# A change to a kernel

A Trainium2 kernel in raw Bass. Each change is traced through the code before it is run; then its result is given, and at the end why.

## The inputs

From the reference program:

~~~python
D_MODEL = 1024
BATCH = 1
SEQ = 512
DEPTH = 2
DEC_BATCH = 8
DEC_SEQ = 4
PAST_LEN = 4096
PAGE_SIZE = 128
POOL_WIDTH = 256
POOL_WINDOWS = (2, 4, 8, 16)
POOL_GROUPS = 4
POOL_GROUP_DIM = POOL_WIDTH // POOL_GROUPS
POOL_HIST = max(POOL_WINDOWS) - 1
CONV_WIDTH = 256
CONV_K = 31
CONV_HIST = CONV_K - 1
N_HEADS = 8
QK_NOPE = 64
QK_ROPE = 32
V_HEAD = 64
Q_LORA = 192
KV_LORA = 128
ROPE_BASE = 10000.0
Q_BLOCK = 128
SCONV_WIDTH = 256
SCONV_K = 3
SCONV_HIST = SCONV_K - 1
N_BRANCH = 4
IN_COLS = POOL_WIDTH + 2 * CONV_WIDTH + Q_LORA + KV_LORA + QK_ROPE + 3 * SCONV_WIDTH + N_BRANCH * D_MODEL
N_GROUPS = 4
EXPERTS_PER_GROUP = 4
N_EXPERTS = N_GROUPS * EXPERTS_PER_GROUP
TOP_K = 2
D_FF_EXPERT = 256
ALPHA = (2 * DEPTH) ** 0.25
BETA = (8 * DEPTH) ** -0.25
LN_EPS = 1e-5
RMS_EPS = 1e-6
kernel_name = 'hybrid_pool_conv_mla_shortconv_hmoe_step'
~~~

The reference program's inputs, by name, type and shape:

~~~text
x_prompt: float32 [1, 512, 1024]
x_sample: float32 [8, 4, 1024]
cache_ckv: float32 [2, 320, 128, 128]
cache_krope: float32 [2, 320, 128, 32]
state_pool: float32 [2, 8, 15, 256]
state_conv: float32 [2, 8, 30, 256]
state_sconv: float32 [2, 8, 2, 256]
page_table: int32 [8, 32]
ln1_g: float32 [2, 1024]
ln1_b: float32 [2, 1024]
ln2_g: float32 [2, 1024]
ln2_b: float32 [2, 1024]
w_in: float32 [2, 1024, 5984]
pool_w: float32 [2, 4, 64, 64]
pool_scale: float32 [2, 256]
conv_w: float32 [2, 31, 256]
conv_b: float32 [2, 256]
conv_ln_g: float32 [2, 256]
conv_ln_b: float32 [2, 256]
q_norm_g: float32 [2, 192]
kv_norm_g: float32 [2, 128]
w_uq: float32 [2, 192, 768]
w_uk: float32 [2, 128, 8, 64]
w_uv: float32 [2, 128, 8, 64]
sconv_w: float32 [2, 3, 256]
p_pool: float32 [2, 256, 1024]
p_conv: float32 [2, 256, 1024]
p_attn: float32 [2, 512, 1024]
p_sconv: float32 [2, 256, 1024]
w_o: float32 [2, 1024, 1024]
router_g: float32 [2, 1024, 4]
router_g_b: float32 [2, 4]
router_e: float32 [2, 1024, 16]
router_e_b: float32 [2, 16]
exp_w_gate: float32 [2, 16, 1024, 256]
exp_w_up: float32 [2, 16, 1024, 256]
exp_w_down: float32 [2, 16, 256, 1024]
~~~

## The kernel

This version passes the check below. Parts that the changes do not touch are left out, as marked.

~~~python
from contextlib import ExitStack
import concourse.bass as bass
from concourse import mybir
ALU = mybir.AluOpType
ACT = mybir.ActivationFunctionType
AX = mybir.AxisListType
F32 = mybir.dt.float32
I32 = mybir.dt.int32
P = 128
D = 1024
KD = D // P
SEQ = 512
# ... lines 13 to 23 left out
NH, NOPE, ROPE, VH = 8, 64, 32, 64
# ... lines 25 to 49 left out
def due(k, sem, n):
    return sem, k.base.get(sem.num, 0) + n
# ... lines 52 to 54 left out
    def step(self, ins):
        ins.then_inc(self.sem, 1)
        self.n += 1
# ... lines 58 to 63 left out
def slot(k, pos, tiles, width):
    return k.ring[:, pos % SLOTS, 0:tiles * width].rearrange("p (k n) -> p k n", k=tiles)
def fill(k, sp, pos, tiles, width, src):
    before = [p for p in range(pos) if p not in POS_SKIP]
# ... lines 68 to 70 left out
    sp.dma_start(slot(k, pos, tiles, width), src).then_inc(k.w_in[pos % SLOTS], 16)
# ... lines 72 to 93 left out
def load_start(k):
    nc = k.nc
    @nc_block(nc)
    def _(block):
# ... lines 98 to 106 left out
        def _(act):
            act.dma_start(k.ident[:], k.d["c_ident"]).then_inc(k.z_out, 16)
# ... lines 109 to 114 left out
            act.dma_start(k.pages[:], pt.broadcast_to([P, DB * NPAGE])).then_inc(k.s_const, 16)
# ... lines 116 to 144 left out
        def _(pe):
            pe.wait_ge(*due(k, k.z_out, 16))
            for u in range(8):
                pe.wait_ge(*due(k, k.s_x[u // 2], 16))
                for j in range(4):
                    f = 4 * (u % 2) + j
                    t = nc.tensor.transpose(k.ps[:, u, j * P:(j + 1) * P], k.xin[:, u // 2, f * P:(f + 1) * P], k.ident[:])
                t.then_inc(k.s_xt, 1)
            pe.wait_ge(*due(k, k.s_x[4], 32))
            for h in range(2):
                pe.wait_ge(*due(k, k.s_xc, h + 1))
                for f in range(KD):
                    t = nc.tensor.transpose(k.ps[:, h, f * HS:(f + 1) * HS], k.xins[0:HS, h, f * P:(f + 1) * P],
                                            k.ident[0:HS, 0:HS])
# ... lines 159 to 181 left out
def first_index(k, dve):
    nc = k.nc
    dve.wait_ge(*due(k, k.s_const, 16 * 10))
    for q in range(8):
        pages = k.pages[:].rearrange("p (n q) -> p n q", q=8)[:, :, q]
        mine = k.pick[:, q:q + 1].broadcast_to([P, DB * LOADS])
# ... lines 188 to 210 left out
    for name, at, n in ROWS:
        queue.dma_start(k.prow[at:at + n, :], d[name][one].rearrange("a (c p) -> (a c) p", p=P)).then_inc(k.s_prm, 16)
    for at, lo, n, out in ((40, 0, P, 0), (41, P, QL - P, 0), (41, 0, 2 * P - QL, QL - P)):
# ... lines 214 to 225 left out
def project(k, l, n2):
    nc, d, ps = k.nc, k.d, k.ps
    @nc_block(nc)
    def _(block):
        @block.sync
        def _(sp):
# ... lines 232 to 237 left out
            for t, r in ((0, P), (1, QL - P)):
                src = d["w_uq"][one, t * P:t * P + r, :].rearrange("a p (h n) -> p (a h) n", h=NH)
                sp.dma_start(k.wuqn[0:r, t].rearrange("p (h n) -> p h n", h=NH), src[:, :, 0:NOPE]).then_inc(k.s_prm2, 16)
                sp.dma_start(k.wuqr[0:r, t].rearrange("p (h n) -> p h n", h=NH), src[:, :, NOPE:NOPE + ROPE]).then_inc(k.s_prm2, 16)
# ... lines 242 to 248 left out
            sp.dma_start(k.rbias[:, 0:NG], d["router_g_b"][one].broadcast_to([P, NG])).then_inc(k.s_prm2, 16)
            sp.dma_start(k.rbias[:, NG:NG + NE], d["router_e_b"][one].broadcast_to([P, NE])).then_inc(k.s_prm2, 16)
# ... lines 251 to 320 left out
        def _(pe):
            pe.wait_ge(*due(k, k.s_prm, 16 * 14))
            nc.tensor.transpose(ps[:, 0, 272:315], k.prow[0:43, :], k.ident[0:43, 0:43])
            for c in range(2):
                nc.tensor.transpose(ps[:, 0, 315 + c * TAPS:315 + (c + 1) * TAPS], k.crow[0:TAPS, c * P:(c + 1) * P], k.ident[0:TAPS, 0:TAPS])
            pe.wait_ge(*due(k, k.s_hist, 64))
            for c in range(2):
                nc.tensor.transpose(ps[:, 0, c * 120:(c + 1) * 120], k.hpool[0:120, c * P:(c + 1) * P], k.ident[0:120, 0:120])
                nc.tensor.transpose(ps[:, 0, 240 + c * 16:256 + c * 16], k.hsc[0:16, c * P:(c + 1) * P], k.ident[0:16, 0:16])
                for g in range(2):
                    t = nc.tensor.transpose(ps[:, 1, c * 240 + g * 120:c * 240 + (g + 1) * 120],
                                            k.hconv[0:120, g, c * P:(c + 1) * P], k.ident[0:120, 0:120])
# ... lines 333 to 352 left out
            for c in range(2):
                for s, (src, hist) in enumerate(((k.up_p, POOLH), (k.glu_p, CONVH))):
                    t = nc.tensor.transpose(ps[0:hist, 2, s * 256 + c * P:s * 256 + (c + 1) * P], src[:, c, SEQ:SEQ + hist], k.ident[:])
# ... lines 356 to 358 left out
                t = nc.tensor.transpose(ps[0:SCH, 3, c * P:(c + 1) * P], k.v_p[:, c, SEQ:SEQ + SCH], k.ident[:])
            t.then_inc(k.a_mm, 1)
            pe.wait_ge(*due(k, k.a_evac, 15))
            for s in range(2):
                for h in range(2):
                    for c in range(2):
                        t = nc.tensor.transpose(ps[0:HS, 4 + s, h * 256 + c * P:h * 256 + (c + 1) * P], k.kcat[:, s, c, h, :], k.ident[:])
            t.then_inc(k.a_mm, 1)
            pe.wait_ge(*due(k, k.a_evac, 16))
            for h in range(2):
                for c in range(2):
                    t = nc.tensor.transpose(ps[0:HS, 6, h * 256 + c * P:h * 256 + (c + 1) * P], k.kcat[:, 2, c, h, :], k.ident[:])
# ... lines 371 to 443 left out
def load_cache(k, pool, s, which=range(4)):
# ... lines 445 to 447 left out
        at = bass.IndirectOffsetOnAxis(ap=k.idx[:, row:row + 1], axis=0)
# ... lines 449 to 457 left out
def attend(k, l):
    nc, d, ps = k.nc, k.d, k.ps
    TURNS = 4 * 4
    S, T, O = 0, 4, 6
# ... lines 462 to 465 left out
    def width(i):
        return (i // 4 + 1) * P
    @nc_block(nc)
    def _(block):
# ... lines 470 to 489 left out
        def _(pool):
# ... lines 491 to 499 left out
            for g in range(2):
                keys = prompt(k.krp[NOPE:HEADK])[:, None].broadcast_to([ROPE, 4, 2, HP])
                nc.gpsimd.tensor_copy(k.k96[NOPE:HEADK, 4 * g:4 * g + 4].rearrange("p n (h t) -> p n h t", h=2), keys).then_inc(k.b_kk, 1)
            pool.wait_ge(*due(k, k.b_kk, 2))
# ... lines 504 to 508 left out
        def _(act):
            s = nc.scalar
            def take(name):
                act.wait_ge(*due(k, k.b_mm, B_AT[name] + 1))
# ... lines 513 to 549 left out
            taken(s.copy(k.vh[:, 2:4], bank("vv1")))
# ... lines 551 to 553 left out
            for i in range(TURNS + 2):
                if i < TURNS:
# ... lines 556 to 558 left out
                    for e in range(2):
                        s.activation(k.prob[:, i % 3, e, 0:width(i)], ps[:, S + 2 * (i % 2) + e, 0:width(i)], ACT.Exp, bias=k.nm[:, i, e:e + 1],
                                     scale=k.rqp[:, i // 4:i // 4 + 1], accum_out=k.sm[:, i, e:e + 1]).then_inc(k.c_exp, 1)
                j = i - 2
                if j >= 0:
                    if j >= 1:
                        act.wait_ge(*due(k, k.c_v, j))
                    for e in range(2):
                        act.wait_ge(*due(k, k.c_t, 2 * j + e + 1))
                        s.copy(k.probT[:, e, 0:width(j)], ps[:, T + e, 0:width(j)]).then_inc(k.c_pt, 1)
        @block.vector
        def _(dve):
            ch = Chain(k, dve, k.b_chD)
            v = nc.vector
            def take(name):
                dve.wait_ge(*due(k, k.b_mm, B_AT[name] + 1))
# ... lines 575 to 593 left out
            ch.step(v.reciprocal(k.rq[:], k.rq[:]))
# ... lines 595 to 598 left out
            ch.step(v.reciprocal(k.rk[:], k.rk[:]))
# ... lines 600 to 602 left out
            ch.step(v.reciprocal(k.rc[:], k.rc[:]))
            ch.settle()
            for c in range(2):
                ch.step(v.tensor_tensor(k.yc[:, c], k.yc[:, c], k.rc[:], ALU.mult))
            ch.settle()
            v.tensor_copy(k.stat[:, 1:2], k.eps[:, 0:1]).then_inc(k.b_z, 1)
            for t in range(2):
                take(f"qr{t}")
                taken(v.tensor_copy(k.qr[:, t], both(f"qr{t}")))
            for t in range(2):
                take(f"rot{t}")
                taken(v.tensor_tensor((k.t1, k.t2)[t][:], both(f"rot{t}"), flat(k.sin), ALU.mult))
                dve.wait_ge(*due(k, k.b_D, b_taken("D", B_AT[f"qr{t}"] + 1)))
                ch.step(v.tensor_tensor(k.qr[:, t], k.qr[:, t], flat(k.cos), ALU.mult))
            take("ql")
            taken(v.tensor_tensor(k.qs.rearrange("p b (n t) -> p b n t", t=DS), bank("ql")[:, 0, 0:NH * 32].rearrange("p (n b t) -> p b n t", n=NH, t=DS),
                                  k.rq[:, 4:36].rearrange("p (b t) -> p b t", t=DS)[:, :, None, :].broadcast_to([P, DB, NH, DS]), ALU.mult))
            ch.settle()
            dve.wait_ge(*due(k, k.b_D, b_taken("D", B_AT["rot1"] + 1)))
            for t in range(2):
                turned = (k.t1, k.t2)[t]
                ch.step(v.tensor_tensor(k.qrs[:, t], k.qr[:, t, :, HP:HN], turned[:, :, HP:HN], ALU.add))
                for j in range(4):
                    r = slice(32 * j, 32 * j + 32)
                    i = v.tensor_tensor(prompt(k.q96[NOPE:HEADK, 4 * t + j]), prompt(k.qr[r, t]), prompt(turned[r]), ALU.add)
                    if j < 3:
                        ch.step(i)
                    else:
                        i.then_inc(k.b_qr, 1)
            ch.settle()
            take("vv0")
            taken(v.tensor_copy(k.vh[:, 0:2], bank("vv0")))
            take("krn")
            v.tensor_copy(k.krn[:], bank("krn")[:, 0, 0:128].rearrange("p (i n) -> p i n", i=4)).then_inc(k.b_kr, 1)
            taken(v.tensor_copy(k.krs[0:HS], bank("krn")[0:HS, 1, 0:64].rearrange("p (i n) -> p i n", i=2)))
            take("qdr")
            dve.wait_ge(*due(k, k.b_zero, 1))
            for j in range(4):
                r = slice(32 * j, 32 * j + 32)
                src = bank("qdr")[r, 0, 0:256].rearrange("p (n h b t) -> p h b n t", n=NH, h=2, b=4)[:, :, j]
# ... lines 643 to 660 stand in the diff
                dve.wait_ge(*due(k, k.c_s, i + 1))
                s = ps[:, S + 2 * (i % 2):S + 2 * (i % 2) + 2, :]
                ch.step(v.tensor_tensor(s[:, :, w - P:w], s[:, :, w - P:w], k.cmask[:, None, :].broadcast_to([P, 2, P]), ALU.add))
                ch.settle()
# ... lines 665 to 676 stand in the diff
            m = nc.tensor
            def buffer(name):
                u = B_AT[name]
                if u >= 4:
                    engine = B_UNITS[u - 4][-1]
                    pe.wait_ge(*due(k, k.b_A if engine == "A" else k.b_D, b_taken(engine, u - 3)))
            def made(ins):
                ins.then_inc(k.b_mm, 1)
            def halves(name, terms):
                buffer(name)
                for h in range(2):
                    for n, (w, x) in enumerate(terms):
                        i = m.matmul(bank(name)[:, h, 0:HN], w, x[:, h], start=(n == 0), stop=(n == len(terms) - 1))
                made(i)
            def queries(i):
                halves(f"qn{i}", [(k.wuqn[:, t, i * P:(i + 1) * P], k.qa[:, t]) for t in range(2)])
            pe.wait_ge(*due(k, k.s_prm2, 16 * 14))
            halves("krr", [(k.sel[:, 2 * P:3 * P], k.qa[:, 1])])
            halves("kro", [(k.rotrep[:], k.qa[:, 1])])
            buffer("qss")
            for i in range(4):
                for t in range(2):
                    m.matmul(bank("qss")[:, 0, i:i + 1], columns(k.sqq[:, t], i // 2, i % 2), k.ones[:, 0:1], start=(t == 0), stop=(t == 1))
            for t in range(2):
                i = m.matmul(bank("qss")[:, 1, 0:32], k.ones[:], k.sqq[:, t, :, HP:HN], start=(t == 0), stop=(t == 1))
            made(i)
            halves("kss", [(k.ones[:], k.sqk[:])])
            halves("cmean", [(k.ones[:], k.y[:, c]) for c in range(2)])
            buffer("wuk")
            for i in range(4):
                t = m.transpose(bank("wuk")[:, 0, i * P:(i + 1) * P], k.wuk[:, i * P:(i + 1) * P], k.ident[:])
            made(t)
            queries(0)
            queries(1)
            pe.wait_ge(*due(k, k.b_sq, 1))
            halves("cvar", [(k.ones[:], k.sqc[:, c]) for c in range(2)])
            queries(2)
# ... lines 714 to 721 left out
            for h in range(NH):
# ... lines 723 to 730 left out
                    t = m.matmul(bank(f"kn{i}")[:, h, 0:HP], k.wuk[:, i * P:(i + 1) * P], k.ckvT[:, h, 0:HP], start=True, stop=True)
                made(t)
            for i in range(2):
                buffer(f"vv{i}")
                for h in range(2):
                    t = m.matmul(bank(f"vv{i}")[:, h, :], columns(k.ckvT, i, h), k.wuv[:], start=True, stop=True)
                made(t)
            buffer("ckvn")
            for i in range(4):
                m.transpose(bank("ckvn")[:, 0, i * P:(i + 1) * P], columns(k.ckvT, i // 2, i % 2), k.ident[:])
            for h in range(2):
                t = m.transpose(bank("ckvn")[0:HS, 1, h * P:(h + 1) * P], k.ckvT[:, h, HP:HN], k.ident[:])
            made(t)
            buffer("krn")
            pe.wait_ge(*due(k, k.b_kr, 1))
            for i in range(4):
                m.transpose(bank("krn")[:, 0, i * 32:(i + 1) * 32], columns(k.krp[0:32], i // 2, i % 2), k.ident[0:32, 0:32])
            for h in range(2):
                t = m.transpose(bank("krn")[0:HS, 1, h * 32:(h + 1) * 32], k.krp[0:32, h, HP:HN], k.ident[0:32, 0:32])
            made(t)
            buffer("qdr")
            pe.wait_ge(*due(k, k.b_qr, 2))
            for h in range(NH):
                t = m.matmul(bank("qdr")[:, 0, h * 32:(h + 1) * 32], k.sel[:, (h % 4) * P:(h % 4 + 1) * P], k.qrs[:, h // 4], start=True, stop=True)
            made(t)
            pe.wait_ge(*due(k, k.b_A, b_taken("A", len(B_UNITS))))
            pe.wait_ge(*due(k, k.b_D, b_taken("D", len(B_UNITS))))
            pe.wait_ge(*due(k, k.b_kk, 2))
            def scores(i):
                qb, pair = i // 4, i % 4
                if i >= 2:
                    pe.wait_ge(*due(k, k.c_exp, 2 * (i - 1)))
                for e in range(2):
                    t = m.matmul(ps[:, S + 2 * (i % 2) + e, 0:width(i)], columns(k.q96[0:HEADK, 2 * pair + e], qb // 2, qb % 2),
                                 k.k96[0:HEADK, 2 * pair + e, 0:width(i)], start=True, stop=True)
                t.then_inc(k.c_s, 1)
            def values(j):
                qb, pair = j // 4, j % 4
# ... lines 769 to 793 stand in the diff
                if 0 <= i - 3:
# ... lines 795 to 803 stand in the diff
    def quadrant(b):
        return slice(32 * b, 32 * b + 32)
    @nc_block(nc)
    def _(block):
        @block.sync
        def _(sp):
            for x in k.prompt_sems:
                sp.sem_clear(x)
            sp.wait_ge(*due(k, k.d_pv, 2 * (STEPS - BUFS) + 2))
            fill_branch(k, l, sp, 0, 0)
        @block.gpsimd
        def _(pool):
            def line_up(u):
                s, g = u // 2, u % 2
                if g == 0:
                    for b in range(4):
                        pool.wait_ge(*due(k, k.c_inr[(s % BUFS) * 4 + b], 16 * (s // BUFS + 1)))
                if u >= 2:
                    pool.wait_ge(*due(k, k.d_krt, u - 1))
                nc.gpsimd.tensor_copy(k.krl[:, g].rearrange("p j (b c) -> p b j c", b=4),
                                      k.ckr[:, s % BUFS, :, g * P:(g + 1) * P].rearrange("p b (j c) -> p b j c", c=ROPE)).then_inc(k.d_krl, 1)
            for u in range(4):
                line_up(u)
            for s in range(BUFS, STEPS):
                line_up(2 * s - 2)
                pool.wait_ge(*due(k, k.d_pv, 2 * (s - BUFS) + 2))
                load_cache(k, pool, s, range(0, 2))
                line_up(2 * s - 1)
                pool.wait_ge(*due(k, k.d_pv, 2 * (s - BUFS) + 3))
                load_cache(k, pool, s, range(2, 4))
            line_up(UNITS - 2)
            line_up(UNITS - 1)
        @block.tensor
        def _(pe):
            m = nc.tensor
            def turn(u):
                s, g = u // 2, u % 2
                if u >= 1:
                    pe.wait_ge(*due(k, k.d_krc, u))
                pe.wait_ge(*due(k, k.d_krl, u + 1))
                for j in range(4):
                    t = m.transpose(ps[:, KR, j * P:(j + 1) * P], k.krl[:, g, j, :], k.ident[:])
                t.then_inc(k.d_krt, 1)
                for b in range(4):
# ... lines 848 to 851 left out
                    for j in range(4):
                        t = m.transpose(ps[:, b % 2, j * P:(j + 1) * P], k.ckv[:, s % BUFS, b, (4 * g + j) * P:(4 * g + j + 1) * P], k.ident[:])
                    t.then_inc(k.d_kt, 1)
            def scores(u):
# ... lines 856 to 859 left out
                m.matmul(ps[:, S + u % 2, :], k.qbd[:, half, :], k.krT[:, u % 2, :], start=True, stop=False, skip_group_check=True)
                pe.wait_ge(*due(k, k.d_kcA, 2 * u + 2))
                pe.wait_ge(*due(k, k.d_kcD, 2 * u + 2))
                for b in range(4):
                    t = m.matmul(ps[quadrant(b), S + u % 2, :], k.qs[:, 4 * half + b, :], k.kT[:, u % 2, b, :], start=False, stop=True, skip_group_check=True)
                t.then_inc(k.d_s, 1)
            def turn_probs(u):
# ... lines 867 to 869 left out
                for j in range(4):
                    t = m.transpose(ps[:, PT, j * P:(j + 1) * P], k.prob2[:, u % 2, j * P:(j + 1) * P], k.ident[:])
                t.then_inc(k.d_pt, 1)
            def values(u):
# ... lines 874 to 876 left out
                for j in range(4):
                    for b in range(4):
                        t = m.matmul(ps[quadrant(b), V, 0:P], k.pT[:, u % 2, j, quadrant(b)], k.ckv[:, s % BUFS, b, (4 * g + j) * P:(4 * g + j + 1) * P],
                                     start=(j == 0), stop=(j == 3), skip_group_check=True)
                t.then_inc(k.d_pv, 1)
            def finish(h):
                pe.wait_ge(*due(k, k.d_fin, h + 1))
                m.transpose(ps[:, MISC, 0:P], k.outs[:, h, :], k.ident[:]).then_inc(k.d_ft, 1)
            m.transpose(ps[:, MISC, 32:32 + HS], k.nmask[0:HS, 0:4].rearrange("p b q -> p (b q)"), k.ident[0:HS, 0:HS])
            for h in range(2):
                for b in range(4):
                    out = ps[quadrant(b), MISC, h * HS:(h + 1) * HS]
                    m.matmul(out, k.qs[:, 4 * h + b, :], k.ckvT[:, h, HP:HN], start=True, stop=False, skip_group_check=True)
                    t = m.matmul(out, k.qbd[:, h, quadrant(b)], k.krnew[:, h, :], start=False, stop=True, skip_group_check=True)
# ... lines 891 to 893 left out
            for h in range(2):
                t = m.transpose(ps[0:HS, MISC, 2 * P + h * P:2 * P + (h + 1) * P], k.pn[:, h, :], k.ident[:])
            t.then_inc(k.d_pnt, 1)
            pe.wait_ge(*due(k, k.d_pnc, 1))
            for h in range(2):
                for b in range(4):
                    t = m.matmul(ps[quadrant(b), V, h * P:(h + 1) * P], k.pnT[0:HS, h, quadrant(b)], k.ckvs[0:HS, h, :], start=True, stop=True, skip_group_check=True)
# ... lines 901 to 940 left out
        def _(dve):
# ... lines 942 to 967 left out
            def gather_values(u):
# ... lines 969 to 973 left out
                if i == STEPS - 1:
                    ch.settle()
                    ch.step(v.reciprocal(k.sums[:, h, 0:1], k.sums[:, h, 0:1]))
# ... lines 977 to 979 left out
            def finish(h):
                dve.wait_ge(*due(k, k.d_ft, h + 1))
                v.tensor_copy(k.lat[:, :, h, :].rearrange("p n (b t) -> p b n t", t=DS),
                              ps[:, MISC, 0:P].rearrange("p (b n t) -> p b n t", b=4, n=NH)).then_inc(k.d_lat, 1)
# ... lines 984 to 1010 left out
def merge(k, l):
    nc, d, ps = k.nc, k.d, k.ps
# ... lines 1013 to 1030 left out
    def _(block):
# ... lines 1032 to 1038 left out
        def _(pe):
            m = nc.tensor
            def product(out, w, x, first):
                for f in range(H):
                    t = m.matmul(out, w[:, f, :], x[:, f, :], start=(first and f == 0), stop=(f == H - 1), skip_group_check=True)
# ... lines 1044 to 1052 left out
            for i in range(4):
                for e in range(2):
                    t = m.matmul(ps[64 * e:64 * e + 64, 7, i * 32:(i + 1) * 32], k.wuv[:, (2 * i + e) * VH:(2 * i + e + 1) * VH], k.lat[:, 2 * i + e],
                                 start=True, stop=True, skip_group_check=True)
# ... lines 1057 to 1208 left out
def norm_shift(dve, v, k, ch, s, i, r):
    dve.wait_ge(*due(k, s.sd, i + 1))
    ch.step(v.reciprocal(k.rn[0:r, i, 0:1], k.rn[0:r, i, 0:1]))
    ch.settle()
    v.scalar_tensor_tensor(k.rn[0:r, i, 1:2], k.mv[0:r, i, 0:1], -1.0, k.rn[0:r, i, 0:1], ALU.mult, ALU.mult).then_inc(s.rs, 1)
# ... lines 1214 to 1216 left out
def norm_apply(act, nc, k, s, i, r, out=None):
    x = k.x1[0:r, i, :]
    act.wait_ge(*due(k, s.rs, i + 1))
    nc.scalar.activation(x if out is None else out, x, ACT.Identity, scale=k.rn[0:r, i, 0:1], bias=k.rn[0:r, i, 1:2]).then_inc(s.z, 1)
def experts(k, l, n1, n2):
    nc, d, ps = k.nc, k.d, k.ps
# ... lines 1223 to 1231 left out
        at = set_of(g) * WSET
# ... lines 1233 to 1240 left out
    def _(block):
        @block.sync
        def _(sp):
# ... lines 1244 to 1249 left out
            if l:
                for n, name in enumerate(("ln2_g", "ln2_b")):
                    sp.dma_start(k.lnq[:, n, :], d[name][bass.ds(l - 1, 1)].broadcast_to([P, D])).then_inc(k.m_ln2, 16)
            for n, name in enumerate(("ln1_g", "ln1_b")):
                sp.dma_start(k.lnp[:, n, :], d[name][one].broadcast_to([P, D])).then_inc(k.m_ln, 16)
# ... lines 1255 to 1283 left out
            if last:
                sp.wait_ge(*due(k, k.m_dn, max(place(g) for g in USES if set_of(g) == WSETS) + 1))
                for n, name in enumerate(("ln2_g", "ln2_b")):
                    sp.dma_start(k.lnp[:, n, :], d[name][one].broadcast_to([P, D])).then_inc(k.m_ln2, 16)
# ... lines 1288 to 1372 left out
        def _(pe):
            m = nc.tensor
            def mix(i):
# ... lines 1376 to 1378 left out
                for f in range(KD):
# ... lines 1380 to 1384 left out
                    else:
                        for q in range(4):
                            t = m.matmul(ps[r * q:r * q + r, 2 * (i % 2), 0:256], merged[:, f, c:c + r], w[:, f % 2, 256 * q:256 * q + 256],
                                         start=(f == 0), stop=(f == KD - 1), skip_group_check=True)
                t.then_inc(k.m_wo, 1)
            def turn1(i):
# ... lines 1391 to 1394 left out
                for f in range(KD):
                    t = m.transpose(ps[:, 4 + f // 4, (f % 4) * P:(f % 4) * P + r], k.xg[0:r, i % 2, f * P:(f + 1) * P], k.ident[0:r, 0:r])
# ... lines 1397 to 1419 left out
            def keep_warm(n):
                for _ in range(n):
                    m.matmul(ps[:, 3, :], k.ident[:], k.sel[:], start=True, stop=True)
# ... lines 1423 to 1437 left out
            def turn(t):
# ... lines 1439 to 1442 left out
                for f in range(KD):
                    i = m.transpose(ps[:, 4 + f // 4, (f % 4) * P:(f % 4 + 1) * P], x[:, f, :], k.ident[:])
# ... lines 1445 to 1450 left out
            def gate_up(t):
# ... lines 1452 to 1458 left out
                for f in range(KD):
                    for r, g in parts(ORDER[t]):
                        i = m.matmul(ps[r, 6 + t % 2, :], k.xgT[:, t % 2, f, r], gate_up_of(g)[:, f], start=(f == 0), stop=(f == KD - 1),
                                     skip_group_check=True)
                i.then_inc(k.m_gu, 1)
            def turn_h(t):
# ... lines 1465 to 1467 left out
                for j in range(2):
                    i = m.transpose(ps[:, 2, j * P:(j + 1) * P], k.h[:, t % 2, j * P:(j + 1) * P], k.ident[:])
                i.then_inc(k.m_ht, 1)
            def down(t):
# ... lines 1472 to 1477 left out
                for j in range(2):
                    for half in range(2):
                        for r, g in parts(ORDER[t]):
                            i = m.matmul(ps[r, half, :], k.hT[:, t % 2, j, r], down_of(g)[:, j, 512 * half:512 * half + 512], start=(j == 0), stop=(j == 1),
                                         skip_group_check=True)
# ... lines 1483 to 1494 left out
            for i, (c, r) in enumerate([] if last else TOKENS):
# ... lines 1496 to 1498 left out
                for f in range(KD):
                    t = m.transpose(ps[:, 4 + 2 * (i % 2) + f // 4, (f % 4) * P:(f % 4) * P + r], k.x1[0:r, i, f * P:(f + 1) * P], k.ident[0:r, 0:r])
# ... lines 1501 to 1573 left out
        def _(dve):
            v = nc.vector
            ch = Chain(k, dve, k.m_chain)
            def step(ins):
                ch.step(ins)
                ch.settle()
            step(v.memset(k.lg[:], 0.0))
            T20 = [P, KD, NG + NE]
            step(v.tensor_tensor(k.rb[:], k.router[:], k.prm[:, 3 * KD:4 * KD, None].broadcast_to(T20), ALU.mult))
            v.tensor_reduce(k.brow[:], k.rb.rearrange("p f c -> p c f"), AX.X, ALU.add).then_inc(k.m_gr, 1)
            step(v.tensor_tensor(k.router[:], k.router[:], k.prm[:, 2 * KD:3 * KD, None].broadcast_to(T20), ALU.mult))
# ... lines 1585 to 1605 left out
            def spread(t, shape):
                return t[:, :, None].broadcast_to(shape)
            T5, T80 = [P, 5, 4], [P, 5, NE]
            dve.wait_ge(*due(k, k.m_lg, 5))
            ch.step(v.tensor_tensor(k.lg[:, 0:4], ps[:, 6, 0:80].rearrange("p (i c) -> p i c", c=20),
                                    k.rbias[:, None, :].broadcast_to([P, 4, 20]), ALU.add))
# ... lines 1612 to 1616 left out
            step(v.tensor_tensor(k.g1[:], k.g1[:], k.rank[:, None, :].broadcast_to(T5), ALU.mult))
# ... lines 1618 to 1620 left out
            step(v.tensor_tensor(k.far.rearrange("p i (g j) -> p i g j", g=NG), el, k.g1[:, :, :, None].broadcast_to([P, 5, NG, EPG]), ALU.mult))
            ch.step(v.tensor_reduce(k.es[:], k.far.rearrange("p i (g j) -> p i j g", g=NG), AX.X, ALU.add))
            step(v.tensor_tensor(k.g1[:], k.g1[:], spread(k.valid, T5), ALU.mult))
            def first(best, hot, n):
                step(v.tensor_reduce(best, k.es[:], AX.X, ALU.max))
                step(v.tensor_tensor(hot[:], k.es[:], spread(best, T5), ALU.is_equal))
                step(v.tensor_tensor(hot[:], hot[:], k.rank[:, None, :].broadcast_to(T5), ALU.mult))
# ... lines 1628 to 1630 left out
                ch.step(v.tensor_tensor(out, k.g1[:, :, :, None].broadcast_to([P, 5, NG, EPG]),
                                        hot[:, :, None, :].broadcast_to([P, 5, NG, EPG]), ALU.mult))
# ... lines 1633 to 1644 left out
            step(v.reciprocal(k.gw[:], k.gw[:]))
            dve.wait_ge(*due(k, k.m_ra, 2))
            step(v.tensor_scalar(b1, k.e2[:], 1.0, None, ALU.add))
            step(v.reciprocal(b1, b1))
# ... lines 1649 to 1656 left out
            step(v.tensor_tensor(k.over[:], k.over[:], k.bits[:, 2:3].broadcast_to([P, NE]), ALU.logical_shift_right))
# ... lines 1658 to 1661 left out
            step(v.scalar_tensor_tensor(k.far[:], pos, float(CAP), k.off[:, None, :].broadcast_to(T80), ALU.is_ge, ALU.mult))
            step(v.tensor_tensor(k.addr[:], pos, k.far[:], ALU.add))
            step(v.tensor_tensor(k.addr[:], k.addr[:], k.first_e[:, None, :].broadcast_to(T80), ALU.add))
            flat_hot = k.hot.rearrange("p n i e -> p n (i e)")
            step(v.tensor_tensor(flat_hot, flat_hot, k.addr.rearrange("p i e -> p (i e)")[:, None, :].broadcast_to([P, 2, 5 * NE]), ALU.mult))
            step(v.tensor_reduce(k.slotf[:], k.hot[:], AX.X, ALU.add))
            step(v.tensor_copy(k.sloti[:], k.slotf[:]))
            ch.step(v.tensor_tensor(k.tile_i[:], k.sloti[:], k.bits[:, None, 0:1].broadcast_to([P, 2, 5]), ALU.logical_shift_right))
            step(v.tensor_tensor(k.sloti[:], k.sloti[:], k.bits[:, None, 1:2].broadcast_to([P, 2, 5]), ALU.bitwise_and))
            tile = k.tile_i.rearrange("p n i -> p (n i)")
            step(v.tensor_tensor(k.into[:], k.iota_t[:, None, :].broadcast_to([P, 10, TILES]), tile[:, :, None].broadcast_to([P, 10, TILES]), ALU.is_equal))
            ch.step(v.tensor_tensor(k.sent.rearrange("p n i c t -> p (n i) c t"), k.into[:, :, None, :].broadcast_to([P, 10, 3, TILES]),
                                    k.meta.rearrange("p n i c -> p (n i) c")[:, :, :, None].broadcast_to([P, 10, 3, TILES]), ALU.mult))
            for n in range(2):
                ch.settle()
                v.tensor_tensor(k.here[:, n], k.iota_p[:, None, :].broadcast_to([P, 5, P]),
                                k.sloti[:, n, :, None].broadcast_to([P, 5, P]), ALU.is_equal).then_inc(k.m_slot, 1)
            step(v.tensor_tensor(k.cmp[:], k.iota_u[:, :, None].broadcast_to([P, MORE, NE]), a[:, None, 8:8 + NE].broadcast_to([P, MORE, NE]), ALU.is_ge))
# ... lines 1680 to 1750 left out
def build(nc, dram):
# ... lines 1752 to 1754 left out
    with ExitStack() as ctx:
# ... lines 1756 to 1758 left out
        k.ps = ctx.enter_context(nc.psum_tensor("ps", [P, 8, 512], F32))
# ... lines 1760 to 1762 left out
        space = sb("space", [P, STREAM + ARENA])
        stream, arena = space[:, 0:STREAM], space[:, STREAM:STREAM + ARENA]
        k.ring = stream[:, 0:SLOTS * SLOT].rearrange("p (s n) -> p s n", s=SLOTS)
        k.ident, k.ones, k.rot = sb("ident", [P, P]), sb("ones", [P, P]), sb("rot", [P, P])
        k.rotrep, k.sel = sb("rotrep", [P, P]), sb("sel", [P, 4 * P])
        k.cos, k.sin, k.pcnt = sb("cos", [P, N]), sb("sin", [P, N]), sb("pcnt", [P, 2, 2, HN])
        k.cmask, k.nmask = sb("cmask", [P, P]), sb("nmask", [HS, DB, 32])
        k.row, k.pages, k.idx = sb("row", [P, 1 + 4 + 8]), sb("pages", [P, DB * NPAGE], I32), sb("idx", [P, DB * LOADS], I32)
        k.idxf, k.idxt, k.pick = sb("idxf", [P, DB * LOADS]), sb("idxt", [P, DB * LOADS]), k.row[:, 5:13]
        k.rank = k.row[:, 1:5]
        k.eps, k.par = sb("eps", [P, 2]), sb("par", [P, 44 + 2 * TAPS])
        k.prm, taps = k.par[:, 0:43], k.par[:, 43:43 + 2 * TAPS].rearrange("p (c t) -> p c t", c=2)
        k.cw, k.sw = taps[:, :, 0:CONVK], taps[:, :, CONVK:TAPS]
        k.fifth = sb("fifth", [P, 4352])
        k.wuqn = k.fifth[:, 0:1024].rearrange("p (t n) -> p t n", t=2)
        k.wuqr = k.fifth[:, 1024:1536].rearrange("p (t n) -> p t n", t=2)
        k.wuk = k.fifth[:, 1536:2048]
        k.tail = k.fifth[0:CONVH, 2048:2816].rearrange("p (s n) -> p s n", s=3)
        k.stail = k.fifth[0:HS, 2816:4352].rearrange("p (s h n) -> p s h n", s=3, h=2)
        k.wuv, k.poolw = sb("wuv", [P, NH * VH]), sb("poolw", [P, 2, P])
        k.router, k.rbias = sb("router", [P, KD, NG + NE]), sb("rbias", [P, NG + NE])
        k.stat = sb("stat", [P, 2])
        at = 0
        def take(*shape):
            nonlocal at
            size = 1
            for x in shape:
                size *= x
            assert at + size <= ARENA, (at, shape)
            t = arena[:, at:at + size]
            at += size
            if len(shape) == 1:
                return t
            names = "abcd"[:len(shape)]
            return t.rearrange(f"p ({' '.join(names)}) -> p {' '.join(names)}", **dict(zip(names, shape)))
        k.xin, k.xins = take(4, D), take(2, D)
        at = 0
        k.pooled, k.y, k.dd = take(2, 2, HN), take(2, 2, HN), take(2, 2, HN)
        k.ckvT, k.ckvn, k.ckvs, k.krn, k.krs = take(2, HN), take(4, P), take(2, P), take(4, 32), take(2, 32)
        k.aa, k.bb, k.yc = k.pooled, k.y, k.y
        shared = at
# ... lines 1804 to 1811 stand in the diff
        at = shared + 4 * 2 * HN
        k.q96, k.k96 = take(NH, 2, HN), take(NH, 512)
        k.vh, k.qs, k.qbd, k.krnew = take(4, 512), take(DB, 32), take(2, P), take(2, HS)
        work = at
        k.qa, k.kva, k.sqk, k.qr = take(2, 2, HN), take(1, 2, HN), take(2, HN), take(2, 2, HN)
        k.krp, k.qrs = take(2, HN), take(2, 2, HS)
        at = work + 3 * 2 * 512 + 2 * 512 + 4 * 32
        k.rqp, k.nrq, k.rq = take(4), take(4), take(36)
        at = queries + 4 * 2 * HN
        k.sqc, k.rk, k.rc = take(2, 2, HN), take(2, HN), take(2, HN)
        at = work - 2 * 2 * HN - DB * 32 - 2 * P - 2 * HS
        k.sqq = take(2, 2, HN)
        at = shared
        k.up_p, k.up_s = take(2, POOLH + SEQ), take(2, DB, POOLH + DS)
        k.wp, k.ws = [take(POOLH + SEQ) for _ in range(2)], [take(DB, POOLH + DS) for _ in range(2)]
        k.glu_p, k.glu_s = take(2, CONVH + SEQ), take(2, DB, CONVH + DS)
        k.v_p, k.v_s = take(2, SCH + SEQ), take(2, DB, SCH + DS)
        k.ga, k.gb = take(2, 2, HN), take(2, 2, HN)
        early = at
        k.cg, k.hh, k.cv = (take(2, 2, HN) for _ in range(3))
        k.kcat = take(3, 2, 2, HS)
        assert at <= work - 2 * 2 * HN - DB * 32 - 2 * P - 2 * HS
        at = early
        k.hpool, k.hconv, k.hsc, k.prow, k.crow = take(256), take(2, 256), take(256), take(P), take(256)
        at = work
        k.prob, k.probT = take(3, 2, 512), take(2, 512)
        k.mx, k.nm, k.sm, k.rs = (take(16, 2) for _ in range(4))
        at = work
        k.krT, k.prob2, k.pT, k.outs = take(2, 512), take(2, 512), take(2, 4, P), take(2, P)
        k.pnT, k.maskT, k.sn, k.pn = take(2, P), take(HS), take(2, HS), take(2, HS)
        k.mxs, k.nmx, k.sums, k.fade, k.top = take(2, 9), take(2, 9), take(2, 9), take(2, 8), take(UNITS)
        at = queries
        k.kT, k.krl = take(2, 4, 512), take(2, 4, P)
        k.ckv = stream[:, 0:BUFS * 4 * 8 * P].rearrange("p (s b n) -> p s b n", s=BUFS, b=4)
        k.ckr = stream[:, BUFS * 4 * 8 * P:BUFS * 4 * 10 * P].rearrange("p (s b n) -> p s b n", s=BUFS, b=4)
        at = queries + 4 * 2 * HN
        k.merged, k.sg = take(KD, 2, HN), take(2, 2, 2, HN)
        k.part, k.spare, late = take(3, HN), take(4 * P), take(2, KD // 2, HN)
        at = queries
# ... lines 1851 to 1854 left out
        at = WSETS * WSET - STREAM
        k.lnp = take(2, D)
        assert at <= queries + 4 * 2 * HN
        at = queries + 4 * 2 * HN
        k.h, k.hT, k.sgf, k.out = take(2, FF), take(2, 2, P), take(2, FF), take(2, D)
        assert at <= queries + 4 * 2 * HN + KD * 2 * HN
        at = queries + 4 * 2 * HN
        k.cmp, k.here, k.into, k.sent = take(MORE, NE), take(2, 5, P), take(10, TILES), take(2, 5, 3, TILES)
        at = queries + 4 * 2 * HN + KD * 2 * HN
        k.x1 = take(5, D)
        at = queries + 4 * 2 * HN + 2 * FF + 2 * 2 * P + 2 * FF + 2 * D
# ... lines 1866 to 1868 left out
        k.gm, k.r1, k.gw, k.e2 = (take(5) for _ in range(4))
        k.b12, k.slotf, k.hot, k.which, k.off = take(2, 5), take(2, 5), take(2, 5, NE), take(MORE), take(NE)
        k.both, k.addr, k.far, k.none = take(5, NE), take(5, NE), take(5, NE), take(MORE)
        k.rb, k.brow = take(KD, NG + NE), take(NG + NE)
        k.wt, k.bn, k.mv, k.rn = take(TILES), take(2, 2, 6), take(5, 2), take(5, 2)
        staged = k.xT.rearrange("p f h n -> p (f h n)")
        k.xgT, k.xg = staged[:, 0:2 * D].rearrange("p (s k n) -> p s k n", s=2, k=KD), staged[:, 2 * D:4 * D].rearrange("p (s n) -> p s n", s=2)
        k.x1T = k.xT.rearrange("p f h n -> p (f h n)")[:, 0:2 * D].rearrange("p (s k n) -> p s k n", s=2, k=KD)
        k.pairs = space[:, WSETS * WSET - 10 * D:WSETS * WSET].rearrange("p (i c n) -> p i c n", i=5, c=2)
        assert WSETS * WSET - 10 * D >= SLOTS * SLOT
        k.lnq = space[:, 5 * SLOT:6 * SLOT].rearrange("p (c n) -> p c n", c=2)
        k.seen, k.run = sb("seen", [P, 6, NE]), sb("run", [P, 2, 8 + NE])
        k.valid, k.before = sb("valid", [P, 5]), sb("before", [P, P])
        k.first_e, k.iota_u, k.more_e, k.wrow = sb("first_e", [P, NE]), sb("iota_u", [P, MORE]), sb("more_e", [P, NE]), sb("wrow", [P, 1])
        k.iota_p, k.iota_t, k.bits = sb("iota_p", [P, P]), sb("iota_t", [P, TILES]), sb("bits", [P, 3], I32)
        k.sloti, k.tile_i = sb("sloti", [P, 2, 5], I32), sb("tile_i", [P, 2, 5], I32)
        k.over = sb("over", [P, NE], I32)
        k.wids, k.ids = sb("wids", [P, MORE], I32), sb("ids", [P, TILES, 2], I32)
        k.meta = sb("meta", [P, 2, 5, 3])
        k.x_rows = nc.dram_tensor("x_rows", [N, D], F32, kind="Internal").ap()
        k.x1_rows = nc.dram_tensor("x1_rows", [N, D], F32, kind="Internal").ap()
        k.y_rows = nc.dram_tensor("y_rows", [2 * N, D], F32, kind="Internal").ap()
        k.gate_table = d["exp_w_gate"].rearrange("l e (p k) n -> (l e p) (k n)", k=KD)
        k.up_table = d["exp_w_up"].rearrange("l e (p k) n -> (l e p) (k n)", k=KD)
        k.down_table = d["exp_w_down"].rearrange("l e (p j) n -> (l e p) (j n)", j=2)
        k.n_pool = d["cache_ckv"].shape[1]
        k.ckv_table = d["cache_ckv"].rearrange("l n (r j) c -> (l n r) (j c)", j=8)
        k.kr_table = d["cache_krope"].rearrange("l n (r j) c -> (l n r) (j c)", j=8)
        def sem(name):
            return ctx.enter_context(nc.semaphore(name))
        k.base, k.per_layer = {}, []
        def layer(name, count):
            k.per_layer.append((sem(name), count))
            return k.per_layer[-1][0]
        k.s_const, k.s_set, k.s_xt, k.s_xc, k.s_idx, k.s_rows, k.z_out = sem("s_const"), sem("s_set"), sem("s_xt"), sem("s_xc"), sem("s_idx"), sem("s_rows"), sem("z_out")
        k.s_x = [sem(f"s_x{i}") for i in range(5)]
        k.w_free = layer("w_free", 38)
        k.s_hist, k.s_prm, k.s_prm2, k.s_out, k.s_kept = layer("s_hist", 64), layer("s_prm", 224), layer("s_prm2", 224), layer("s_out", 624), layer("s_kept", 32)
        k.a_mm, k.a_evac, k.a_zero, k.a_done, k.a_chain = layer("a_mm", 19), layer("a_evac", 19), layer("a_zero", 5), layer("a_done", 2), layer("a_chain", 176)
        k.b_mm, k.b_A, k.b_D, k.b_zero, k.b_sq = layer("b_mm", 27), layer("b_A", 16), layer("b_D", 11), layer("b_zero", 1), layer("b_sq", 3)
        k.b_yc, k.b_z, k.b_qn, k.b_ckv, k.b_kr = layer("b_yc", 2), layer("b_z", 1), layer("b_qn", 2), layer("b_ckv", 1), layer("b_kr", 3)
        k.b_qr, k.b_kk, k.b_chD = layer("b_qr", 2), layer("b_kk", 2), layer("b_chD", 51)
        k.c_s, k.c_t, k.c_v, k.c_m, k.c_exp = sem("c_s"), sem("c_t"), sem("c_v"), sem("c_m"), sem("c_exp")
        k.c_on, k.c_pt, k.c_ct, k.c_cc = sem("c_on"), sem("c_pt"), sem("c_ct"), sem("c_cc")
        k.d_sn, k.d_krt, k.d_krc, k.d_kt = layer("d_sn", 1), layer("d_krt", 16), layer("d_krc", 16), layer("d_kt", 64)
        k.d_kcA, k.d_kcD, k.d_s, k.d_m, k.d_exp = layer("d_kcA", 32), layer("d_kcD", 32), layer("d_s", 16), layer("d_m", 18), layer("d_exp", 16)
        k.d_fade, k.d_pt, k.d_ptc, k.d_pv, k.d_o = layer("d_fade", 16), layer("d_pt", 16), layer("d_ptc", 16), layer("d_pv", 16), layer("d_o", 17)
        k.d_pn, k.d_pnt, k.d_pnc, k.d_pvn, k.d_fin = layer("d_pn", 2), layer("d_pnt", 1), layer("d_pnc", 1), layer("d_pvn", 1), layer("d_fin", 2)
        k.d_ft, k.d_lat, k.d_chain, k.d_krl = layer("d_ft", 2), layer("d_lat", 2), layer("d_chain", 55), layer("d_krl", 16)
        k.e_cm, k.e_c, k.e_g, k.e_sg, k.e_p = layer("e_cm", 1), layer("e_c", 1), layer("e_g", 80), layer("e_sg", 64), layer("e_p", 32)
        k.e_mg, k.e_t = layer("e_mg", 32), layer("e_t", 24)
        k.e_k, k.e_a, k.e_s, k.e_x = layer("e_k", 48), layer("e_a", 48), layer("e_s", 64), layer("e_x", 4)
        k.m_ln, k.m_res, k.m_wo, k.m_wid = layer("m_ln", 32), layer("m_res", 160), layer("m_wo", 5), layer("m_wid", 1)
        k.m_tail = layer("m_tail", 1)
        k.m_gr, k.m_br = k.s_x[2], k.s_x[3]
        k.per_layer += [(k.m_gr, 1), (k.m_br, 1)]
        k.m_lg, k.m_r, k.m_ra, k.m_chain, k.m_hot = layer("m_lg", 5), layer("m_r", 2), layer("m_ra", 2), layer("m_chain", 107), layer("m_hot", 1)
        k.m_pos, k.m_slot, k.m_back, k.m_ids, k.m_ln2 = layer("m_pos", 1), layer("m_slot", 2), layer("m_back", 1), layer("m_ids", 1), sem("m_ln2")
        k.m_rows = [layer(f"m_rows{i}", 32) for i in range(5)]
        k.m_xt, k.m_xtc, k.m_gu, k.m_sg, k.m_h = layer("m_xt", TILES), layer("m_xtc", TILES), layer("m_gu", TILES), layer("m_sg", TILES), layer("m_h", TILES)
        k.m_ht, k.m_htc, k.m_dn, k.m_yA, k.m_yD = layer("m_ht", TILES), layer("m_htc", TILES), layer("m_dn", TILES), layer("m_yA", TILES), layer("m_yD", TILES)
        loads = [sum(set_of(e) == i for e in range(NE)) for i in range(WSETS + 2)]
        k.w_gu = [layer(f"w_gu{i}", 32 * loads[i]) for i in range(WSETS)] + [k.s_x[4], k.s_x[0]]
        k.w_dn = [layer(f"w_dn{i}", 16 * loads[i]) for i in range(WSETS)] + [k.s_x[1], k.s_xc]
        for i in (WSETS, WSETS + 1):
            k.per_layer += [(k.w_gu[i], 32 * loads[i]), (k.w_dn[i], 16 * loads[i])]
        k.w_in = [layer(f"w_in{i}", n) for i, n in enumerate((112, 96, 96, 96, 112, 96, 112))]
        k.c_in = [sem(f"c_in{i}") for i in range(BUFS * 4)]
        k.c_inr = [sem(f"c_inr{i}") for i in range(BUFS * 4)]
        k.pool_sems = k.c_in + k.c_inr
        assert [s.num for s in k.pool_sems] == list(range(k.c_in[0].num, k.c_in[0].num + len(k.pool_sems)))
        k.g_in, k.y_out = k.pool_sems[0:2], k.pool_sems[2:4]
        k.o_in = [k.pool_sems[4 + 2 * i:6 + 2 * i] for i in range(WSETS + 2)]
        k.prompt_sems = [k.c_s, k.c_t, k.c_v, k.c_m, k.c_exp, k.c_on, k.c_pt, k.c_ct, k.c_cc]
        n1, n2 = Tiles(), Tiles()
        n1.mv, n1.sd, n1.rs, n1.z, n1.x = (layer(f"n1_{name}", 5) for name in ("mv", "sd", "rs", "z", "x"))
        n1.t, n1.c, n1.r, n1.st = layer("n1_t", 5), layer("n1_c", 5), layer("n1_r", 5), k.pool_sems[16]
        n2.mv, n2.sd, n2.rs, n2.z, n2.x, n2.t, n2.c = k.prompt_sems[0:7]
        n2.p = k.prompt_sems[8]
        k.m_y4, k.m_y = k.prompt_sems[5], k.prompt_sems[7]
        k.m_td = k.prompt_sems[7]
        norms = (n1, n2)
# ... lines 1951 to 1973 left out
def constants():
# ... lines 1975 to 1995 left out
    nmask = np.full((HS, DB, NH, DS), NEG, f)
# ... lines 1997 to 2022 left out
~~~

## The check

Each version is built for the chip and then run in the instruction-level simulator with its race detector on. The run must end, and the outputs must be finite and agree with the reference within bounds. A version can fail by a data race, a semaphore race, a deadlock, NaN or inf, wrong values, a read of memory that it has not written, or a refusal by the build. The simulator fills memory that was never written with NaN and refuses most reads of bytes that still belong to an earlier tile.

## Change 1, to the kernel above

~~~diff
--- before.py
+++ after.py
@@ -643,18 +643,15 @@
                 size = k.rq[r, 4:36].rearrange("p (h b t) -> p h b t", h=2, b=4)[:, :, j, None, :].broadcast_to([32, 2, NH, DS])
                 i = v.tensor_tensor(k.qbd[r, :, 32 * j:32 * j + 32].rearrange("p h (n t) -> p h n t", n=NH), src, size, ALU.mult)
             taken(i)
-            def block_out(qb):
-                dve.wait_ge(*due(k, k.c_exp, 8 * qb + 8))
-                n = 4 * qb
-                ch.step(v.reciprocal(k.rs[:, n:n + 4], k.sm[:, n:n + 4]))
+            def divide(i):
+                dve.wait_ge(*due(k, k.c_exp, 2 * i + 2))
+                ch.step(v.reciprocal(k.rs[:, i, :], k.sm[:, i, :]))
                 ch.settle()
-                dve.wait_ge(*due(k, k.c_v, n + 4))
-                if qb >= 2:
-                    dve.wait_ge(*due(k, k.c_ct, qb - 1))
-                v.tensor_tensor(k.oq[:, qb % 2].rearrange("p (n c) -> p n c", c=VH), ps[:, O + qb % 2, :].rearrange("p (n c) -> p n c", c=VH),
-                                k.rs[:, n:n + 4].rearrange("p i e -> p (i e)")[:, :, None].broadcast_to([P, NH, VH]), ALU.mult).then_inc(k.c_on, 1)
+                for e in range(2):
+                    p = k.prob[:, i % 3, e, 0:width(i)]
+                    v.tensor_scalar(p, p, k.rs[:, i, e:e + 1], None, ALU.mult).then_inc(k.c_on, 1)
             def block_keep(qb):
-                dve.wait_ge(*due(k, k.c_ct, qb + 1))
+                dve.wait_ge(*due(k, k.c_v, 4 * qb + 4))
                 v.tensor_copy(columns4(k.cc, qb), ps[:, O + qb % 2, :].rearrange("p (i n) -> p i n", i=4)).then_inc(k.c_cc, 1)
             for i in range(TURNS):
                 w = width(i)
@@ -665,12 +662,12 @@
                 ch.step(v.tensor_reduce(k.mx[:, i, :], s[:, :, 0:w], AX.X, ALU.max))
                 ch.settle()
                 v.tensor_scalar(k.nm[:, i, :], k.mx[:, i, :], k.nrq[:, i // 4:i // 4 + 1], None, ALU.mult).then_inc(k.c_m, 1)
+                if i >= 1:
+                    divide(i - 1)
                 if i % 4 == 3 and i >= 7:
-                    block_out(i // 4 - 1)
-                if i % 4 == 1 and i >= 9:
-                    block_keep(i // 4 - 2)
+                    block_keep(i // 4 - 1)
+            divide(TURNS - 1)
             block_keep(2)
-            block_out(3)
             block_keep(3)
         @block.tensor
         def _(pe):
@@ -769,25 +766,20 @@
                 pe.wait_ge(*due(k, k.c_pt, 2 * j + 2))
                 if qb >= 2 and pair == 0:
                     pe.wait_ge(*due(k, k.c_cc, qb - 1))
-                for e in range(2):
-                    n = 2 * pair + e
-                    for b in range(qb + 1):
-                        t = m.matmul(ps[:, O + qb % 2, n * VH:(n + 1) * VH], k.probT[:, e, b * P:(b + 1) * P], k.vh[:, b, n * VH:(n + 1) * VH],
-                                     start=(b == 0), stop=(b == qb))
+                for b in range(qb + 1):
+                    for e in range(2):
+                        n = 2 * pair + e
+                        t = m.matmul(ps[VH * e:VH * e + VH, O + qb % 2, pair * P:(pair + 1) * P], k.vh[:, b, n * VH:(n + 1) * VH],
+                                     k.probT[:, e, b * P:(b + 1) * P], start=(b == 0), stop=(b == qb), skip_group_check=True)
                 t.then_inc(k.c_v, 1)
             def turn(j):
                 for e in range(2):
-                    pe.wait_ge(*due(k, k.c_exp, 2 * j + e + 1))
+                    pe.wait_ge(*due(k, k.c_on, 2 * j + e + 1))
                     if j >= 1:
                         pe.wait_ge(*due(k, k.c_pt, 2 * j - 1 + e))
                     for b in range(j // 4 + 1):
                         t = m.transpose(ps[:, T + e, b * P:(b + 1) * P], k.prob[:, j % 3, e, b * P:(b + 1) * P], k.ident[:])
                     t.then_inc(k.c_t, 1)
-            def block_turn(qb):
-                pe.wait_ge(*due(k, k.c_on, qb + 1))
-                for i in range(4):
-                    t = m.transpose(ps[:, O + qb % 2, i * P:(i + 1) * P], k.oq[:, qb % 2, i * P:(i + 1) * P], k.ident[:])
-                t.then_inc(k.c_ct, 1)
             for i in range(TURNS + 3):
                 if i < TURNS:
                     scores(i)
@@ -795,9 +787,6 @@
                     values(i - 3)
                 if 0 <= i - 2 < TURNS:
                     turn(i - 2)
-                if i % 4 == 0 and i >= 8:
-                    block_turn(i // 4 - 2)
-            block_turn(3)
 def attend_sample(k, l):
     nc, ps = k.nc, k.ps
     KR, S, PT, V, MISC = 2, 3, 5, 6, 7
@@ -1804,8 +1793,6 @@
         k.wukT, k.t1, k.t2 = take(NH, P), take(2, HN), take(2, HN)
         at = shared
         k.lat = take(NH, 2, HS)
-        at = shared
-        k.oq = take(2, 512)
         at = shared + 4 * 2 * HN
         k.cc = take(4, 2, HN)
         queries = at
~~~

### Trace

1. Inventory.
- Hunk 1: `block_out` becomes `divide(i)`. It touches `k.sm`, `k.rs`, `k.prob[:, i % 3]`, `c_exp`, `c_on` and the chain semaphore `b_chD`. `block_keep` now waits on `c_v` instead of `c_ct`.
- Hunk 2: `divide(i - 1)` runs each turn and `block_keep` runs at i = 7, 11, 15. The tail is `divide(15)`, `block_keep(2)`, `block_keep(3)`.
- Hunk 3: `values` writes channels by queries into `ps[64e:64e+64, O + qb % 2, pair*128..]`. `turn` waits on `c_on`. `block_turn` goes.
- Hunk 4: the `block_turn` calls go.
- Hunk 5: `k.oq` goes.

2. Is the new result layout the one that `block_keep` expects? Before, the transpose of `oq` columns i*128.. put heads 2i, 2i+1 (64 channels each) on partitions and queries on columns i*128... Now head n = 2*pair+e has stationary `vh[:, b, n*64..]` (K=128 keys, M=64) and moving `probT[:, e, b*P..]` (N=128). It lands on partitions 64e..64e+63, columns pair*128... The two layouts are identical. Output starts 0 and 64 are legal column tiles, and each output stays in one bank.

3. Do the interleaved groups spoil each other's written-bits? At qb=3 the order is (b0,e0 start), (b0,e1 start), (b1,e0), and so on. The PSUM page says a first matmul clears the bank only on the quadrants it writes. For e=0 these are quadrants 0-1, and for e=1 quadrants 2-3, so neither clears the other. The next pair's start clears the bits of finished pairs but not their data. Both heads use row tile 0 with different column tiles, which may share a bank. This is sound.

4. `prob` through the first trips. ACT writes turn 0 and `c_exp` reaches 2. DVE at i=1 runs `divide(0)`: it waits for `c_exp` 2, computes the reciprocal, settles, then scales each e with `c_on` going to 1 and 2. PE trip 2 runs `turn(0)`, waiting on `c_on` 1 and 2. ACT then copies to `probT` after `c_t`. Slot reuse by turn 3 is guarded in left-out lines of ACT. If that guard is on `c_t`, the transposes come after the division and it still covers the new access.

5. Can this cycle deadlock? At trip 10 PE issues scores(10), values(7), turn(8). turn(8) needs `c_on` 18, from `divide(8)` at DVE i=9, which needs scores(9) of trip 9. Last: turn(15) at trip 17 needs `c_on` 32 from `divide(15)` after the loop, whose `c_exp` 32 depends only on scores(15). `block_keep(0)` at i=7 needs `c_v` 4 from values(3) at trip 6. values(8) at trip 11 needs `c_cc` 1, given at i=7. values(12) at trip 15 needs `c_cc` 2, given at i=11. `block_keep(2)` at i=15 needs `c_v` 12 from trip 14. No cycle appears.

6. `block_keep(2)` runs twice: once at i=15 and once in the tail. The second copy reads bank O+0, while turns 12 to 15 write bank O+1, so nothing changes its source. It rewrites the same `cc` bytes with the same values from the same engine, with the settle of `divide(15)` between. `c_cc` ends at 5, and the largest printed wait is 2. This is redundant, and the values stay right.

7. `cc` starts at `shared + 4 * 2 * HN`, where `q96` also starts. Block qb of `cc` lies over heads 0-3, block qb of `q96`. `block_keep(qb)` waits for `c_v` 4qb+4, which lies behind exp, and so behind the scores, of all four pairs of that block. The overwritten queries are already consumed. Removing `oq` leaves `queries` unchanged, because `at` is reset before `cc`.

8. Semaphore totals. `c_on` and `c_ct` are plain `sem(...)`, listed in `k.prompt_sems` and cleared at the start of `attend_sample`, so totals of 32 and 0 carry no constant. `b_chD` differs: `layer("b_chD", 51)`. `Chain(k, dve, k.b_chD)` increments it once per `ch.step`.

9. Does 51 equal the passing total? Printed steps before the turns: reciprocals of rq, rk, rc, 3; `yc` products, 2; `qr` times cos, 2; the `qrs`/`q96` loop, (1+3)*2 = 8. Sum 15. The turns give 2*16 = 32 (mask add and max reduce). `block_out` gives 4. The total is 15+32+4 = 51, exact, so the left-out lines hold no further step. In the changed version `divide` runs 16 times with one step each, giving 15+32+16 = 63. The constant 51 is not in the diff.

10. What does the constant govern? `due` returns `k.base.get(sem.num, 0) + n`, and `per_layer` holds (semaphore, count). The lines that update `base` are left out, but the names and `due` point to the count being added after each layer. In layer 0 the base is 0 and every settle is exact. In layer 1 the base is 51 while the semaphore stands at 63.

11. Layer 1 by hand. The steps on `rq`, `rk`, `rc` bring n to 3, and `ch.settle()` before `tensor_tensor(k.yc[:, c], k.yc[:, c], k.rc[:], ALU.mult)` waits for 54. The value is already at least 63, so nothing is held. The in-place reciprocal of `k.rc` directly precedes its reader. The vector page states that DRAIN does not make a same-engine read-after-write safe without a semaphore, so this pair is unordered. The same happens later: the mask add into PSUM and its `tensor_reduce`, and `rs` used as a pointer scalar just after its reciprocal, all wait for a count met 12 steps early.

12. Could it surface as something else? The waits are satisfied too early, never too late, so there is no hang. All increments come from the one in-order chain, so the stale count shows as unordered memory accesses. A count assertion in the left-out builder lines would turn it into a refusal, and none is printed.

13. Weighing: layer 0 traces clean in layout, PSUM flags and cycle order, and the duplicate keep is harmless. The 12 extra chain steps against the unchanged 51 remove the settle protection in layer 1 on every schedule. The forecast is a data race on the vector engine in the second layer, with a builder check on totals as the lesser alternative.

Verdict before the run: it fails with a data race (chance of passing: 5 in 100).

### Result

The version failed with a data race.

~~~text
RaceCondition: Single-core race (core 0)
READ(space) without proper synchronization with prior op WRITE(space) which is DVE instruction #1050, but this READ is only synchronized with DVE instructions through #1047.
Prior Instruction I-8818 : DVE Reciprocal wait:S[b_A]>=17 out=[dt.float32@space_set+37576:[[37888, 128], [1, 36]]] in=[dt.float32@space_set+37576:[[37888, 128], [1, 36]]]  update:S[b_chD]++1
Current Instruction I-8820 : DVE TensorScalarPtr wait:S[b_chD]>=52 out=[dt.float32@space_set+37568:[[37888, 128], [1, 4]]] in=[dt.float32@space_set+37576:[[37888, 128], [1, 4]], 0.10206207261596575] op0=AluOpType.mult reverse0=False op1=AluOpType.bypass reverse1=False apply_transpose=False is_tensor_scalar_addr=False is_scalar_tensor_tensor=False is_tensor_tensor_scan=False negate_second_output=False  update:S[b_qn]++1
~~~

## Trying a fix

Step 10 found this fault. The message shows its layer 1 case: I-8818, the `rq` reciprocal, is the first chain step, and I-8820 waits for `S[b_chD]>=52`, 51 + 1, which 63 already meets. The declared count must become 63.

~~~diff
--- before.py
+++ after.py
@@ -1895,5 +1895,5 @@
         k.b_mm, k.b_A, k.b_D, k.b_zero, k.b_sq = layer("b_mm", 27), layer("b_A", 16), layer("b_D", 11), layer("b_zero", 1), layer("b_sq", 3)
         k.b_yc, k.b_z, k.b_qn, k.b_ckv, k.b_kr = layer("b_yc", 2), layer("b_z", 1), layer("b_qn", 2), layer("b_ckv", 1), layer("b_kr", 3)
-        k.b_qr, k.b_kk, k.b_chD = layer("b_qr", 2), layer("b_kk", 2), layer("b_chD", 51)
+        k.b_qr, k.b_kk, k.b_chD = layer("b_qr", 2), layer("b_kk", 2), layer("b_chD", 63)
         k.c_s, k.c_t, k.c_v, k.c_m, k.c_exp = sem("c_s"), sem("c_t"), sem("c_v"), sem("c_m"), sem("c_exp")
         k.c_on, k.c_pt, k.c_ct, k.c_cc = sem("c_on"), sem("c_pt"), sem("c_ct"), sem("c_cc")
~~~

With 63 as the layer's count, the first settle of layer 1 waits for 64, which only the new reciprocal can supply. The risk is a miscount: a number too high would deadlock there. The passing total of 51 supports it, since only four steps became sixteen. The repeated `block_keep(2)` stays harmless, and `c_on` carries no layer count. A second fault later in layer 1 is possible but unlikely. Chance of passing: 90 in 100.

The patched version passed the check.

The run confirms that 63 is the count the layers need, and with it the forecast's reading of four steps as sixteen; the patched version was not run on a chip. The patch cures the fault: each settle of the second layer again waits for its own step. It gives up neither an overlap nor a part of the change. The repeated `block_keep(2)` remains as a redundant copy.

## Why change 1 failed

The deciding rule is from the Trainium skill's page "VectorE: DVE Perf Modes": DRAIN does not make a same-engine read-after-write safe. Before the change, the exact total of 51 made each settle of the second layer wait for its own step. A chip would likely be harmed too, for instance at `k.rs[:, i, e:e + 1]` with e = 0, a per-partition scalar read straight after its reciprocal. The page measured such a read as stale where a `tensor_reduce` had made the scalar (this kernel: not run on a chip).

The trace in hindsight. The forecast before the first run was right, and steps 8 to 11 decided it. One clause of step 5 is too narrow: `c_exp` 32 does not depend only on scores(15), since the exp also takes `k.nm` as its bias, which the vector engine writes at i=15. That write comes before `divide(15)`, so the finding of no cycle stands. Step 11 worked its example at the `k.rc` settle with 54, while the message reports the earlier pair after `k.rq`, by the same arithmetic. Step 10 rested on left-out lines for how `base` advances; the wait in the message bears its reading out. Step 12's doubt about a builder assertion is settled: the build gave a program. Step 4 placed the slot guard of `k.prob` in unseen lines, but a guard is printed: `act.wait_ge(*due(k, k.c_t, 2 * j + e + 1))`, taken with j = 0 at i = 2, orders the transposes of turn 0, and the division before them, ahead of the exp of turn 3. The patched version changes the constant alone and passed, so the slot reuse, the PSUM groups and the repeated `block_keep(2)` of step 6 stand in a passing run.

To carry over. When a change adds or removes increments of a semaphore whose per-layer total is a written constant, recount the increments of a whole layer against that constant. A total that is too small leaves the first layer exact and lets waits on that semaphore in the next layer pass early; one that is too large can leave waits there that are never met.
